# A change to a kernel

A Trainium2 kernel in Tile. Each change is traced through the code before it is run; then its result is given, and at the end why.

## The inputs

From the reference program:

~~~python
D_MODEL = 1024
BATCH = 1
SEQ = 256
DEPTH = 2
N_MIXERS = 2
N_SSM_LAYERS = (DEPTH + 1) // 2
N_ATTN_LAYERS = DEPTH // 2
SSM_WIDTH = D_MODEL
SSM_GROUP = 16
SSM_GROUPS = SSM_WIDTH // SSM_GROUP
SSM_STATE = 64
DT_MIN = 1e-3
DT_MAX = 1e-1
HEAD_DIM = 128
N_HEADS = D_MODEL // HEAD_DIM
ATTN_WIDTH = N_HEADS * HEAD_DIM
ROT_DIM = HEAD_DIM // 4
ROPE_THETA = 500000.0
MOBA_BLOCK = 256
MOBA_TOPK = 3
Q_CHUNK = 128
NORM_EPS = 1e-6
CHUNK = 64
SUB_CHUNK = 16
POOL_WIDTH = 512
POOL_GROUPS = 4
POOL_WINDOWS = (2, 4, 8, 16)
POOL_GROUP_DIM = POOL_WIDTH // POOL_GROUPS
HGRN_HEADS = 4
HGRN_EXPAND = 128
HGRN_HEAD_DIM = 128
HGRN_FORGET = HGRN_HEADS * HGRN_EXPAND
HGRN_INPUT = HGRN_HEADS * HGRN_HEAD_DIM
N_BRANCHES = 2
D_IN = POOL_WIDTH + 2 * HGRN_FORGET + 2 * HGRN_INPUT + N_BRANCHES * D_MODEL
D_FF = 2816
EPS = 1e-6
_drawn_inputs = setup_inputs
def setup_inputs(seed=0):
    out = dict(first_inputs(seed))
    for name, value in second_inputs(seed + 1).items():
        if name != "x":
            out[name + "_2"] = value
    return out
def setup_inputs(seed=0):
    import zlib
    import numpy as np
    out = dict(_drawn_inputs(seed))
    spreads = {}
    factors = {'norm_g': 5.89,
     'ssm_a_re': 8.0,
     'ssm_b_re': 3.524,
     'ssm_b_im': 3.595,
     'ssm_c_re': 3.57,
     'ssm_c_im': 3.528,
     'ssm_b_glu': 8.0,
     'attn_q_gain': 8.0,
     'attn_k_gain': 8.0,
     'lb_logits_2': 183.042,
     'hgrn_norm_2': 192.795,
     'ffn1_norm_2': 8.0,
     'ffn1_w_gate_2': 3.776,
     'ffn1_w_up_2': 3.54,
     'ffn1_w_down_2': 3.532,
     'mix_norm_2': 32.544,
     'pool_scale_2': 64.0,
     'ffn2_norm_2': 8.0,
     'ffn2_w_gate_2': 3.787,
     'ffn2_w_up_2': 3.546,
     'ffn2_w_down_2': 3.543}
    for name, (base, spread) in spreads.items():
        noise = np.random.default_rng([zlib.crc32(name.encode()), seed]).standard_normal(out[name].shape)
        drawn = base * np.exp(spread * noise) if base else spread * noise
        out[name] = __import__('jax').numpy.asarray(drawn.astype(out[name].dtype))
    for name, factor in factors.items():
        out[name] = (out[name] * factor).astype(out[name].dtype)
    return out
~~~

## The kernel

This version passes the check below. Parts that the changes do not touch are left out, as marked.

~~~python
from contextlib import ExitStack
from itertools import islice, zip_longest
import numpy as np
import concourse.bass as bass
import concourse.tile as tile
from concourse import mybir
F32 = mybir.dt.float32
F32R = mybir.dt.float32r
I32 = mybir.dt.int32
U8 = mybir.dt.uint8
AF = mybir.ActivationFunctionType
ALU = mybir.AluOpType
AX = mybir.AxisListType
PSUM = bass.MemoryType.PSUM
P = 128
T = 256
D = 1024
KC = D // P
EPS = 1e-6
NEG = -3.0e38
# ... lines 21 to 26 stand in the diff
        self.nc = tc.nc
        self.const = ctx.enter_context(tc.tile_pool(name="const", bufs=1))
        self.wp = ctx.enter_context(tc.tile_pool(name="wp", bufs=4))
        self.ap = ctx.enter_context(tc.tile_pool(name="ap", bufs=1))
        self.ps = ctx.enter_context(tc.tile_pool(name="ps", bufs=4, space=PSUM))
        self.n = 0
    def name(self, s):
        self.n += 1
        return f"{s}_{self.n}"
    def c(self, shape, name, dtype=F32):
        return self.const.tile(shape, dtype, tag=name, name=name)
    def e(self, shape, name, dtype=F32):
        return self.ap.tile(shape, dtype, tag="e", name=self.name(name), bufs=8)
    def f(self, shape, name, dtype=F32):
        return self.ap.tile(shape, dtype, tag="f", name=self.name(name), bufs=3)
    def t(self, shape, name, dtype=F32):
        return self.ap.tile(shape, dtype, tag="t", name=self.name(name), bufs=6)
    def big(self, shape, name, dtype=F32):
        return self.ap.tile(shape, dtype, tag="big", name=self.name(name), bufs=1)
    def s(self, shape, name, bufs=4):
        return self.ap.tile(shape, F32, tag="s", name=self.name(name), bufs=8)
    def psum(self, tag, shape, name):
        return self.ps.tile(shape, F32, tag=tag, name=self.name(name), bufs=4)
    def raw(self, src, kc, cols):
        raw = self.wp.tile([P, kc, cols], F32, tag="raw", name=self.name("raw"), bufs=3)
        self.nc.sync.dma_start(raw, src.rearrange("(c p) n -> p c n", p=P))
        return raw
    def high(self, raw, kc, cols):
        hi = self.wp.tile([P, kc, cols], F32R, tag="whi", name=self.name("whi"))
        self.nc.scalar.copy(hi, raw)
        return hi
    def low(self, raw, hi, kc, cols):
        lo = self.wp.tile([P, kc, cols], F32R, tag="wlo", name=self.name("wlo"))
# ... lines 60 to 94 stand in the diff
                    self.ready += 1
                yield
# ... lines 97 to 105 stand in the diff
                return self.flush()
            if self.ready > self.taken + 2 - self.held:
                return
            next(self.conv)
    def flush(self):
        while self.lows:
            self.lower()
    def take(self):
        i = self.taken
        while self.ready <= i:
            next(self.conv)
        while self.done <= i:
            self.lower()
        self.taken += 1
        return self.parts[i]
    def slot(self, mm, tasks=(), pe=(), conv=4):
        tasks = list(tasks)
        if conv > 2 and self.ready < self.taken + 2:
            conv += 2
        n = max(len(tasks), 1)
        done = 0
        for i in range(n):
            if i < len(tasks):
                tasks[i]()
            k = conv * (i + 1) // n
            self.convert(k - done)
            done = k
        if conv < 4:
            self.flush()
        pe = sorted(pe, key=lambda x: x[0])
        at = 0
        for _ in mm:
            while pe and pe[0][0] <= at:
                pe.pop(0)[1]()
            at += 1
        for _, f in pe:
            f()
    def products(self, acc, w, x, ks):
        for m in range(2):
            for k in ks:
                sl = slice(m * P, (m + 1) * P)
                self.mm3(acc[:, m], [y[:, k, sl] for y in w], [y[:, k] for y in x], k == 0 and m == 0, k == KC - 1 and m == 1)
                yield
    def rows_of(self, acc, x, w, k0, n, first, last):
        for t in range(2):
            for k in range(n):
# ... lines 152 to 163 stand in the diff
        for _ in self.products(acc, w, x, ks):
            pass
    def split(self, hi, lo, x):
        self.nc.scalar.copy(hi, x)
        self.nc.vector.tensor_tensor(lo, x, hi.bitcast(F32), op=ALU.subtract)
    def split_scaled(self, hi, lo, x, g):
        nc = self.nc
        nc.scalar.activation(hi, x, AF.Copy, scale=g)
        nc.vector.scalar_tensor_tensor(lo, x, g, hi.bitcast(F32), op0=ALU.mult, op1=ALU.subtract)
    def rsqrt(self, x, n):
        y = self.s([P, n], "rs")
        for _ in self.newton(x, y, n):
            pass
        return y
    def newton(self, x, y, n):
        nc = self.nc
        a = self.s([P, n], "ra")
        nc.vector.tensor_scalar(y.bitcast(I32), x.bitcast(I32), -0.5, 1597463007.0, op0=ALU.mult, op1=ALU.add)
        yield
        for _ in range(3):
            nc.vector.tensor_tensor(a, x, y, op=ALU.mult)
            yield
            nc.vector.scalar_tensor_tensor(a, a, -0.5, y, op0=ALU.mult, op1=ALU.mult)
            yield
            nc.vector.scalar_tensor_tensor(y, a, 1.5, y, op0=ALU.add, op1=ALU.mult)
            yield
    def between(self, steps, every):
        for i, _ in enumerate(steps):
            if i % every == every - 1:
                self.convert(1)
    def rows(self, col, blocks):
        ps = self.psum("acc", [P, blocks * P], "row")
        for b in range(blocks):
            self.nc.tensor.matmul(ps[:, b * P:(b + 1) * P], col[:, b:b + 1].broadcast_to([P, P]), self.ident,
                                  start=True, stop=True)
        return ps
def bc2(r):
    return r[:, None, :].broadcast_to([P, 2, T])
class Norm:
    def __init__(self, K, h, g, tag):
        self.K, self.h, self.g, self.tag = K, h, g, tag
        self.tp = {}
        self.ss = K.s([P, 2, 2], "ss")
        self.x = None
    def half(self, hf, t):
        return self.h[:, t, hf * 512:(hf + 1) * 512]
    def leave(self, hf, t, acc):
        hs = self.half(hf, t)
        self.K.nc.vector.tensor_tensor(hs, acc, hs, op=ALU.add)
    def square(self, hf, t):
        K = self.K
        K.nc.scalar.activation(K.t([P, 512], "sq"), self.half(hf, t), AF.Square, accum_out=self.ss[:, t, hf:hf + 1])
    def turn(self, hf, t):
        K = self.K
        for c in range(4):
            if t == 0 and c % 2 == 0:
                self.tp[hf, c // 2] = K.psum(self.tag, [P, 2, 2, P], "tp")
            k = 4 * hf + c
            K.nc.tensor.transpose(self.tp[hf, c // 2][:, c % 2, t], self.h[:, t, k * P:(k + 1) * P], K.ident)
    def parts(self, hf):
        K = self.K
        if self.x is None:
            self.x = [K.e([P, KC, T], n, F32R) for n in ("xghi", "xglo")]
        for i in range(2):
            p = self.tp[hf, i].rearrange("p c t q -> p c (t q)")
            ks = [4 * hf + 2 * i + c for c in range(2)]
            gs = [self.g[:, k:k + 1] for k in ks]
            for c, k in enumerate(ks):
                K.nc.scalar.activation(self.x[0][:, k], p[:, c], AF.Copy, scale=gs[c])
            for c, k in enumerate(ks):
                K.nc.vector.scalar_tensor_tensor(self.x[1][:, k], p[:, c], gs[c], self.x[0][:, k].bitcast(F32),
                                                 op0=ALU.mult, op1=ALU.subtract)
    def done(self, t):
        pass
    def begin(self, per):
        def second():
            self.turn(1, 1)
            self.parts(1)
            for t in range(2):
                self.square(1, t)
        return [(per - 1, lambda: self.turn(1, 0)), (3 * per - 1, second)]
    def col_(self):
        K = self.K
        x = K.s([P, 2], "ms")
        K.nc.vector.tensor_tensor(x, self.ss[:, :, 0], self.ss[:, :, 1], op=ALU.add)
        K.nc.vector.tensor_scalar(x, x, 1.0 / D, EPS, op0=ALU.mult, op1=ALU.add)
        self.col = K.rsqrt(x, 2)
    def half_col(self):
        K = self.K
        self.col05 = K.s([P, 2], "col05")
        K.nc.vector.tensor_scalar(self.col05, self.col, 0.5, None, op0=ALU.mult)
    def rows(self):
        self.ps = self.K.rows(self.col, 2)
    def row_(self):
        K = self.K
        self.R = K.ap.tile([P, T], F32, tag="rstd", name=K.name("rstd"), bufs=2)
        K.nc.vector.tensor_copy(self.R, self.ps)
def row_units(w, c, n=KC):
    return [(4, 512, [(0, w[k * P:(k + 4) * P, c:c + 512])]) for k in range(0, n, 4)]
def out_units(w):
    return row_units(w, 0) + row_units(w, 512)
def out_project(K, get, x, nxt, tasks=(), pe=()):
    for hf in range(2):
        acc = K.pair()
        for kh in range(2):
            if hf and not kh:
                def turned():
                    nxt.turn(0, 1)
                    nxt.parts(0)
                    for t in range(2):
                        nxt.square(0, t)
                pe = [(3, lambda: nxt.turn(0, 0)), (4, turned)]
            K.slot(K.rows_of(acc, x, get(), 4 * kh, 4, kh == 0, kh == 1), tasks, pe)
# ... lines 277 to 307 stand in the diff
        parts[j] = hh[:, 0], hh[:, 1]
    def down(j, w, hf, t):
        for k in range(2):
            c0 = hf * 512
            K.mm3(acc[hf][t], [a[:, k, t * P:(t + 1) * P] for a in parts[j]], [a[:, k, c0:c0 + 512] for a in w],
                  j == 0 and k == 0, j == n - 1 and k == 1)
            yield
# ... lines 315 to 343 stand in the diff
        divide(j)
    K.slot(downs(j - 1, w[0], ((0, 0), (0, 1), (1, 0))), [lambda: gated(j, 0), lambda: gated(j, 1)],
           [(2, lambda: turn(j, 0)), (4, turned)])
    K.held = 1
    w.append(K.take())
    K.slot(downs(j, w[1], ((0, 0), (0, 1))))
    for t in range(2):
        nxt.leave(0, t, acc[0][t])
    def rest():
        yield from down(j - 1, w[0], 1, 1)
        yield from down(j, w[1], 1, 0)
        nxt.leave(1, 0, acc[1][0])
        nxt.parts(0)
        for t in range(2):
            nxt.square(0, t)
        nxt.done(0)
        yield from down(j, w[1], 1, 1)
    K.slot(rest(), [], [(1, lambda: nxt.turn(0, 0)), (2, lambda: nxt.turn(0, 1))], conv=0)
    K.held = 0
    nxt.leave(1, 1, acc[1][1])
    nxt.done(1)
G = 64
NS = 64
CH = 16
L = 4
J = T // L
NPR = G // 2
def ssm(K, x, g, gcol, w_in, a_re, a_im, log_dt, b_re, b_im, c_re, c_im, d_skip, w_glu, rest0, rest1, rest2, w_out, follow):
    nc = K.nc
    V = nc.vector
    ws = []
    def load():
        s = len(ws)
        ws.append(K.raw(w_in[:, s * 256:(s + 1) * 256], KC, 256))
    h = K.h
    prm = K.t([NPR, 3, P], "prm")
    ldt = K.s([NPR, 2], "ldt")
    nc.scalar.dma_start(ldt, log_dt.rearrange("(q g) -> q g", g=2))
# ... lines 382 to 384 left out
    g16 = K.t([2 * KC, P], "norm_g_rows")
    nc.scalar.dma_start(g16, g.rearrange("l (m p) -> (l m) p", p=P))
    nc.sync.dma_start(h[:, 1], x[P:T])
    w0 = K.wp.tile([P, KC, 256], F32, tag="raw", name=K.name("raw"), bufs=3)
    for k in range(0, KC, 4):
        nc.sync.dma_start(w0[:, k:k + 4], w_in[k * P:(k + 4) * P, 0:256].rearrange("(c p) n -> p c n", p=P))
    ws.append(w0)
    raw = K.e([P, 2, 2, NPR, CH], "bc")
    for i, b in enumerate((b_re, b_im)):
        nc.sync.dma_start(raw[:, 0, i], b.rearrange("(q g) p c -> (g p) q c", g=2))
    load()
    cin = K.e([P, 2, KC, 2, NS], "cin")
    for i, c in enumerate((c_re, c_im)):
        nc.sync.dma_start(cin[:, i, :, 0], c.rearrange("(m g) c p -> (g c) m p", m=KC))
    load()
    dsk = K.s([P, KC], "dsk")
# ... lines 401 to 403 left out
    bx = [K.e([P, 2, L, 8, 2 * CH], "bx") for _ in range(4)]
    bps = [K.wp.tile([P, 2, 2, NPR, CH], F32, tag="wlo", name=K.name("bp")) for _ in range(2)]
    bp = [bps[t // 2][:, t % 2] for t in range(L - 1)] + [raw[:, 0]]
    S = K.big([P, 2, NPR, J + 1], "S")
# ... lines 408 to 413 left out
    pt, pd = K.psum("acc", [P, 2, NPR], "pt"), K.psum("ps", [P, NPR], "pd")
    nc.tensor.transpose(pd, prm[:, 2], K.ident[:NPR, :NPR])
    for i in range(2):
        nc.tensor.transpose(pt[:, i], prm[:, i], K.ident[:NPR, :NPR])
# ... lines 418 to 420 left out
    nc.scalar.copy(warm, K.ones)
    xg = K.e([P, KC, T], "xg")
    xps = [K.psum("acc" if 0 < k < 3 else "ps", [P, 2, 2, P], "xp") for k in range(4)]
    for t in range(2):
        for k in range(KC):
            nc.tensor.transpose(xps[k // 2][:, k % 2, t], h[:, t, k * P:(k + 1) * P], K.ident)
        if t == 0:
            gp = K.psum("acc", [P, 2 * KC], "gp")
            nc.tensor.transpose(gp, g16, K.ident[:2 * KC, :2 * KC])
            nc.scalar.copy(gcol.rearrange("p l m -> p (l m)"), gp)
    xps = [x.rearrange("p i t c -> p i (t c)") for x in xps]
    for k in range(KC):
        nc.scalar.activation(xg[:, k], xps[k // 2][:, k % 2], AF.Copy, scale=gcol[:, 0, k:k + 1])
    ss = K.s([P, 2], "ss")
    for t in range(2):
        nc.scalar.activation(K.f([P, D], "sq"), h[:, t], AF.Square, accum_out=ss[:, t:t + 1])
    us = {}
    def proj(s):
        us[s] = K.psum("ps", [P, 2, T], "g")
        for m in range(2):
            for k in range(KC):
                nc.tensor.matmul(us[s][:, m], ws[s][:, k, m * P:(m + 1) * P], xg[:, k], start=k == 0, stop=k == KC - 1)
                yield
    def run(gen, n=None):
        for _ in islice(gen, n):
            pass
    def weave(gen, fill, n=1):
        for _ in gen:
# ... lines 449 to 457 left out
    t0, t1, t2, t3, t4, t5, mag, em, th, r, sn, cm = (new() for _ in range(12))
    ar, ai, fr, nfi, nr, den, nai1 = (new() for _ in range(7))
# ... lines 460 to 464 left out
        V.tensor_tensor(out, a, b, op=op)
    def ts(out, a, s1, s2, op0=ALU.mult, op1=ALU.add):
        V.tensor_scalar(out, a, s1, s2, op0=op0, op1=op1)
    def stt(out, a, s, b, op0=ALU.mult, op1=ALU.add):
        V.scalar_tensor_tensor(out, a, s, b, op0=op0, op1=op1)
# ... lines 470 to 487 left out
    def trig():
# ... lines 489 to 498 left out
        V.tensor_scalar(r, r, 0.5, None, op0=ALU.mult)
# ... lines 500 to 503 left out
        for _ in zip_longest(horner(t4, t3, [(-1.0) ** i / fact[2 * i + 1] for i in range(1, 7)]),
# ... lines 505 to 516 left out
    def powers():
# ... lines 518 to 522 left out
        for _ in zip_longest(magnitude(), trig()):
            pass
# ... lines 525 to 529 left out
    def factors():
# ... lines 531 to 540 left out
        tt(t0, t3, t0, ALU.subtract)
# ... lines 542 to 544 left out
    def squarings():
        wr, wi = ar, ai
        for i in range(4):
# ... lines 548 to 551 left out
            tt(pw[:, 0], t0, t1, ALU.subtract)
# ... lines 553 to 556 left out
    def norm():
        ms, y, a = (K.s([P, 2], x) for x in ("ms", "rs", "ra"))
        V.tensor_scalar(ms, ss, 1.0 / D, EPS, op0=ALU.mult, op1=ALU.add)
# ... lines 560 to 562 left out
        for _ in range(3):
# ... lines 564 to 569 left out
        stat.append(y)
    powers()
    def turn_c(i, m0):
        ct = K.psum("acc", [P, 4, P], "ct")
        for m in range(4):
            nc.tensor.transpose(ct[:, m], cin[:, i, m0 + m], K.ident)
        def evac():
            for gg in range(2):
                s = slice(gg * NS, (gg + 1) * NS)
                nc.scalar.mul(raw[s, 1, i, 4 * m0:4 * m0 + 16],
                              ct[s].rearrange("p m (q g c) -> p (m q) g c", g=2, c=CH)[:, :, gg], 1.0 - 2.0 * i)
        return evac
    def cmul(out, v, zr, zi):
        m1, m2 = (K.f([P, 2, NPR, CH], "m1") for _ in range(2))
        br, bi = (c[:, None, :, None].broadcast_to([P, 2, NPR, CH]) for c in (zr, zi))
        V.tensor_tensor(m1, v, br, op=ALU.mult)
        yield
        V.tensor_tensor(m2, v, bi, op=ALU.mult)
        yield
        V.tensor_tensor(out[:, 0], m1[:, 0], m2[:, 1], op=ALU.subtract)
        yield
        V.tensor_tensor(out[:, 1], m1[:, 1], m2[:, 0], op=ALU.add)
    def spread(dst, src):
        for b in range(4):
            for gg in range(2):
                nc.scalar.activation(dst(b)[:, :, :, gg * CH:(gg + 1) * CH], src[:, :, b * 8:b * 8 + 8], AF.Copy,
                                     scale=own[:, gg:gg + 1])
    def perm(ap):
        return ap.rearrange("p (j t) -> p t j", t=L)
    u = K.e([P, KC, L, J], "u")
# ... lines 600 to 602 left out
    vt = [K.wp.tile([P, 2, 2, L, P], F32, tag="whi", name=K.name("vt")) for _ in range(4)]
    def turn_b(m):
        for i in range(2):
            vp = K.psum(("acc", "ps")[m // 4], [P, L, P], "vp")
            for t in range(L):
                nc.tensor.transpose(vp[:, t], bx[m // 2][:, i, t, 4 * (m % 2):4 * (m % 2) + 4].rearrange("p q c -> p (q c)"),
                                    K.ident)
                yield
            nc.scalar.copy(vt[m // 2][:, m % 2, i], vp)
    def step(out, a, v, add):
        w, n = v.shape[2:]
        m1, m2 = (K.t([P, 2, w, n], "m") if n > 1 else K.s([P, 2, w, n], "m") for _ in range(2))
        br, bi = (c[:, :, :, None].broadcast_to([P, 2, w, n]) for c in (a[:, 0:2], a[:, 2:4]))
        V.tensor_tensor(m1, v, br, op=ALU.mult)
# ... lines 617 to 621 left out
    def drive(hf):
        vq = [K.psum("acc", [P, 4, 2, J], "vq") for _ in range(4)]
        for m in range(4):
            for i in range(2):
                for t in range(L):
                    for q in range(4):
                        s = slice(32 * q, 32 * q + 32)
# ... lines 629 to 631 left out
    def settle(hf, vq, q, i):
# ... lines 633 to 635 left out
        else:
            nc.scalar.copy(dst, vq[q][:, :, i])
    def level(b, i, out, v):
        ps = slice(8 * b, 8 * b + 8)
        o = S[:, :, ps, out]
        return step(o, apow[i][:, :, ps], S[:, :, ps, v], o)
    def pre4(b):
        return level(b, 1, slice(2, None, 2), slice(1, None, 2))
    def pre8(b):
        return level(b, 2, slice(4, None, 4), slice(2, None, 4))
# ... lines 646 to 649 left out
    def post8(b):
        return level(b, 2, slice(2, J, 4), slice(0, J, 4))
    def post4(b):
        return level(b, 1, slice(1, J, 2), slice(0, J, 2))
    def kernels(hf):
        kps = K.psum("ps", [P, 4, L, 2 * CH], "kps")
# ... lines 656 to 668 left out
    def within(m):
        b = m // 2
        for d in range(L):
            for q in range(4):
                s = slice(32 * q, 32 * q + 32)
# ... lines 674 to 685 left out
    def silu(s):
        zz = z[:, 2 * (s - 4):2 * (s - 4) + 2]
        nc.scalar.activation(zz, zz, AF.Silu)
    def parts_high(b):
        nc.scalar.copy(yhi[:, 2 * b:2 * b + 2], yf[:, 2 * b:2 * b + 2])
    def parts_low(b):
        s = slice(2 * b, 2 * b + 2)
        V.tensor_tensor(ylo[:, s], yf[:, s], yhi[:, s].bitcast(F32), op=ALU.subtract)
# ... lines 694 to 697 left out
    def unit_raw():
        s = len(wr)
        if s < 4:
            wr.append(K.raw(w_glu[:, s * 256:(s + 1) * 256], KC, 256))
        elif s < 8:
            k = (s % 2) * 512
            wr.append(K.raw(w_out[k:k + 512, (s - 4) // 2 * 512:(s - 4) // 2 * 512 + 512], 4, 512))
        else:
            wr.append(None)
            K.load()
    def unit_high():
        s = len(wh)
        wh.append(K.high(wr[s], *((KC, 256) if s < 4 else (4, 512))))
    def unit_low():
        s = len(wl)
        wl.append(K.low(wr[s], wh[s], *((KC, 256) if s < 4 else (4, 512))))
        unit_raw()
    wr, wh, wl = [], [], []
    load()
    spread(lambda b: bx[b][:, :, 3], bp[3])
    nc.scalar.copy(cin[:, :, :, 1], cin[:, :, :, 0])
    nm = norm()
# ... lines 720 to 722 left out
    load()
    rp = K.rows(stat[0], 2)
    R = K.ap.tile([P, T], F32, tag="rstd", name=K.name("rstd"), bufs=2)
# ... lines 726 to 741 left out
    load()
    evac_u(2)
    cur, nxt = raw[:, 1], raw[:, 0]
# ... lines 745 to 752 left out
    cp = [K.wp.tile([P, 2, L, 8, 2 * CH], F32, tag="wlo", name=K.name("cp")) for _ in range(4)]
# ... lines 754 to 768 left out
    for m in range(4, KC):
        run(p3, 2)
        run(turn_b(m))
    load()
# ... lines 773 to 783 left out
    load()
# ... lines 785 to 789 left out
    skip = K.t([P, KC, 2 * CH], "skip")
    V.tensor_tensor(skip, K.eye32[:, None, :].broadcast_to([P, KC, 2 * CH]),
                    dsk[:, :, None].broadcast_to([P, KC, 2 * CH]), op=ALU.mult)
    kt = K.e([P, KC, L, 2 * CH], "kt")
    ch = chain()
    for hf in range(2):
# ... lines 796 to 801 left out
    yps = [K.psum("acc", [P, 2, L, J], "yps") for _ in range(4)]
    for m in range(KC):
        within(m)
    z = K.e([P, KC, L, J], "z")
# ... lines 806 to 808 left out
    y = K.e([P, KC, L, J], "y")
    yf = y.rearrange("p m t j -> p m (t j)")
    zf = z.rearrange("p m t j -> p m (t j)")
    yhi, ylo = K.e([P, KC, T], "yhi", F32R), K.e([P, KC, T], "ylo", F32R)
    for _ in range(3):
# ... lines 814 to 834 left out
    ohi, olo = K.e([P, KC, T], "ohi", F32R), K.e([P, KC, T], "olo", F32R)
    acc = [K.psum("ps", [P, 2, T], "g") for _ in range(2)]
    def some(s, a, b, ks, first=False, last=False):
        for m in range(2):
            for k in ks:
                nc.tensor.matmul(acc[s][:, m], a[s][:, k, m * P:(m + 1) * P], b[:, k], start=first and m == 0 and k == 0,
                                 stop=last and m == 1 and k == KC - 1)
    for s in range(2):
        some(s, wh, yhi, range(6), first=True)
# ... lines 844 to 848 left out
    for s in range(2):
        some(s, wl, yhi, range(8), last=True)
    ts = []
    def sigmoid(s):
        ts.append(K.t([P, 2, T], "gl"))
        for m in range(2):
            nc.scalar.activation(ts[s][:, m], acc[s][:, m], AF.Sigmoid, bias=b_glu[:, 2 * s + m:2 * s + m + 1])
    def multiply(s):
        ms = slice(2 * s, 2 * s + 2)
        V.tensor_tensor(ts[s], ts[s], yf[:, ms], op=ALU.mult)
        V.tensor_tensor(ts[s], ts[s], zf[:, ms], op=ALU.mult)
    def divide(s):
        ms = slice(2 * s, 2 * s + 2)
        o = [x[:, ms].rearrange("p m (j t) -> p m t j", t=L) for x in (ohi, olo)]
        K.split(*o, ts[s].rearrange("p m (t j) -> p m t j", t=L))
# ... lines 864 to 870 left out
    for s in range(2):
        divide(s)
    unit_high()
    unit_low()
    K.logits = rest2()
    for s in range(2, 4):
        acc.append(K.psum("ps", [P, 2, T], "g"))
        for ks in (range(6), range(6, 8)):
            K.gemm_part(acc[s], (wh[s], wl[s]), (yhi, ylo), ks)
        sigmoid(s)
        multiply(s)
        divide(s)
    for _ in range(2):
        unit_high()
        unit_low()
    ahead = follow()
    last = iter(list(zip(wh[4:], wl[4:])))
    K.held = 4
    def get():
        K.held -= 1
        return next(last)
    out_project(K, get, (ohi, olo), ahead)
    return ahead
H = 8
RH = 16
def rope_tables(K, cos_sin, gain, name):
# ... lines 897 to 899 left out
    col = K.c([P, 1], name + "c")
    G.dma_start(col, gain.rearrange("(p o) -> p o", o=1))
    G.memset(col[0:2 * RH], 1.0)
    tab = K.c([P, 2, 2, 2, RH], name + "t")
    for cs in range(2):
        for half in range(2):
            G.tensor_tensor(tab[:, cs, half], cos_sin[:, cs], gb[:, half][:, None, :].broadcast_to([P, 2, RH]), op=ALU.mult)
    return tab, col
def attention_units(w_in, w_out):
    return ([u for s in range(6) for u in row_units(w_in, s * 512)] +
            [(KC, 256, [(0, w_in[:, s * 256:(s + 1) * 256])]) for s in range(12, 16)] + out_units(w_out))
def attention(K, h, norm, q_rope, k_rope, nxt):
    nc = K.nc
    V = nc.vector
    qk = K.big([P, 2, 2, D], "qk")
# ... lines 915 to 917 left out
    v = K.e([P, 2, D], "v")
# ... lines 919 to 921 left out
    scale = float(P) ** -0.5
    acc, ss, rs, m, tp = {}, {}, {}, {}, {}
# ... lines 924 to 932 left out
    def scales(p):
        if p == 0:
            V.tensor_tensor(c2, norm.col, norm.col, op=ALU.mult)
            V.tensor_scalar(c2, c2, 1.0 / P, None, op0=ALU.mult)
        rs[p] = K.s([P, 2, 4], "rs")
        def steps():
# ... lines 939 to 943 left out
            V.tensor_tensor(rs[p], rs[p], norm.col[:, :, None].broadcast_to([P, 2, 4]), op=ALU.mult)
        K.between(steps(), 3)
    def copies(p):
        hv = heads(p)
        for i in range(4):
            nc.scalar.activation(hv[:, 0, i], acc[p][0][:, i * P:(i + 1) * P], AF.Copy, scale=rs[p][:, 0, i:i + 1])
            V.tensor_scalar(hv[:, 1, i], acc[p][1][:, i * P:(i + 1) * P], rs[p][:, 1, i:i + 1], None, op0=ALU.mult)
    def rope(p):
# ... lines 952 to 954 left out
        def tb(cs, half):
            return tab[:, cs, half][:, :, None, :].broadcast_to([P, 2, 4, RH])
        mm = K.t([P, 4, 2, 4, RH], "m")
        V.tensor_tensor(mm[:, 0], x1, tb(0, 0), op=ALU.mult)
        V.tensor_tensor(mm[:, 1], x2, tb(1, 1), op=ALU.mult)
        V.tensor_tensor(mm[:, 2], x2, tb(0, 1), op=ALU.mult)
        V.tensor_tensor(mm[:, 3], x1, tb(1, 0), op=ALU.mult)
        V.tensor_tensor(x1, mm[:, 0], mm[:, 1], op=ALU.subtract)
        V.tensor_tensor(x2, mm[:, 2], mm[:, 3], op=ALU.add)
    def turn(p, i):
        hv = heads(p)
        tp[p, i] = K.psum("acc", [P, 2, 2, P], "tp")
        for j in range(2):
            for t in range(2):
                nc.tensor.transpose(tp[p, i][:, j, t], hv[:, t, 2 * i + j], K.ident)
    def turned(p, i):
        hh = 4 * (p % 2) + 2 * i
        dst, (_, gain) = ((qT, q_rope), (kT, k_rope))[p // 2]
# ... lines 973 to 990 left out
    def divide(hp):
        p, su = pp[hp]
        V.reciprocal(su, su)
        for i in range(2):
            for j, sl in enumerate((slice(0, P), slice(P, 3 * P))):
                V.tensor_scalar(p[:, i, sl], p[:, i, sl], su[:, i, j:j + 1], None, op0=ALU.mult)
# ... lines 997 to 1028 left out
    def merge(s):
        sl = slice(2 * s, 2 * s + 2)
        V.tensor_tensor(z[:, sl], z[:, sl], kT[:, sl], op=ALU.mult)
        K.split(o2[0][:, sl], o2[1][:, sl], z[:, sl])
    tasks = [[] for _ in range(17)]
# ... lines 1034 to 1036 left out
    def first(s, f, *a):
        tasks[s].insert(0, lambda: f(*a))
    def mm(s, place, f, *a):
# ... lines 1040 to 1081 left out
    for s in range(16):
        if s < 12:
            if s % 2 == 0:
                acc[s // 2] = K.pair()
            mm = K.rows_of(acc[s // 2], norm.x, K.take(), 4 * (s % 2), 4, s % 2 == 0, s % 2 == 1)
        else:
            acc["z", s - 12] = K.psum("ps", [P, 2, T], "z")
            mm = K.products(acc["z", s - 12], K.take(), norm.x, range(KC))
        K.slot(mm, tasks[s], pe[s], conv=2 if s == 0 else 1 if s == 15 else 4)
# ... lines 1091 to 1093 left out
PAD = 16
def lower_bounds(K, lg, out):
    nc = K.nc
    V = nc.vector
# ... lines 1098 to 1118 left out
    V.tensor_scalar(omb, omb, 0.0, None, op0=ALU.max)
# ... lines 1120 to 1124 left out
        V.tensor_scalar(z, x, 0.0, LARGE, op0=ALU.is_le, op1=ALU.mult)
# ... lines 1126 to 1128 left out
def hybrid_units(w_in, w_pool, w_hgrn, w_out):
    def cols(*cs):
# ... lines 1131 to 1134 left out
def hybrid(K, h, norm, pool_w, pool_scale, lb, bounds, hgrn_norm, nxt):
    nc = K.nc
    V = nc.vector
    work = K.e([P, HH * 3 * P + 2 * T], "at")
    at = work[:, 0:HH * 3 * P].rearrange("p (h t) -> p h t", h=HH)
# ... lines 1140 to 1153 left out
    acc, zz, E, lv, ops, st, rp = {}, {}, {}, {}, {}, {}, {}
    pool, hn, pl, m2, tp = {}, {}, {}, {}, {}
    def pair(hp):
        return slice(2 * hp, 2 * hp + 2)
    def flat(t, hp):
        return t[:, pair(hp)].rearrange("p h t -> p (h t)")
# ... lines 1160 to 1162 left out
        V.tensor_tensor(dst, acc[s], bc2(norm.R), op=ALU.mult)
# ... lines 1164 to 1170 left out
        nc.scalar.activation(out, out, AF.Exp, scale=-1.0)
# ... lines 1172 to 1178 left out
    def forgot(hp):
        z, l = zz[hp]
        ks = k[:, pair(hp)]
        V.scalar_tensor_tensor(ks, z, 0.0, l, op0=ALU.max, op1=ALU.add)
        V.scalar_tensor_tensor(l, z, 0.0, l, op0=ALU.min, op1=ALU.subtract)
        nc.scalar.activation(ks, ks, AF.Exp, scale=-1.0)
        if lb is not None:
            for i in range(2):
                hd = 2 * hp + i
                la, lc, _ = (lb[:, j, hd:hd + 1] for j in range(3))
# ... lines 1189 to 1202 left out
    def blocks(hp):
        return at[:, pair(hp)].rearrange("p h (b t) -> p h b t", t=P)[:, :, 0::2]
    def same(hp):
        lv[hp, 0] = ps = K.psum("acc", [P, 2, 2, P], "lv")
        for i in range(4):
            sl = slice(i * P, (i + 1) * P)
# ... lines 1209 to 1222 left out
    def level(hp, n):
# ... lines 1224 to 1226 left out
        for i in range(4):
            o = ps[:, i // 2, i % 2]
            if n < 5:
                sl = slice(i * P, (i + 1) * P)
# ... lines 1231 to 1235 left out
    def put(hp, n):
        ps, dst = lv[hp, n], blocks(hp)
# ... lines 1238 to 1244 left out
    def exponents64(hp):
        e, e2 = E[hp, 6] = K.t([P, 2 * T], "E"), K.t([P, 2 * T], "E2")
        b4, ev, e2v = (t.rearrange("p (h c s) -> p h c s", h=2, c=4) for t in (flat(b, hp), e, e2))
        def last(c):
# ... lines 1249 to 1254 left out
        hv, bh = halves(e, None, 64), halves(b, hp, 64)
# ... lines 1256 to 1304 left out
    def gate(hp):
        sl = pair(hp)
# ... lines 1307 to 1312 left out
    def gate_low(hp):
        sl = pair(hp)
        V.tensor_tensor(hn[0][:, 1, sl], osb[:, sl], hn[0][:, 0, sl].bitcast(F32), op=ALU.subtract)
    def window(i):
# ... lines 1317 to 1325 left out
        more = K.f([P, 3 - i, PAD + T], "ws") if i < 3 else None
        sh = w // 2
        def add(dst, g0, g1):
            a = prev[:, g0:g1]
            V.tensor_add(dst[:, :, w - 1:], a[:, :, w - 1:], a[:, :, w - 1 - sh:PAD + T - sh])
# ... lines 1331 to 1338 left out
    def mixed(i):
# ... lines 1340 to 1360 left out
    def turn(c, t):
        for k in range(4):
            if t == 0 and k % 2 == 0:
                tp[c, k // 2] = K.psum("acc", [P, 2, 2, P], "tpm")
            nc.tensor.transpose(tp[c, k // 2][:, k % 2, t], gt[:, 0, t, (4 * c + k) * P:(4 * c + k + 1) * P], K.ident)
# ... lines 1366 to 1371 left out
    tasks = [[] for _ in range(23)]
# ... lines 1373 to 1375 left out
    def mm(s, place, f, *a):
# ... lines 1377 to 1379 left out
    do(2, norm.row_, key=0)
    extra = 0 if lb is None else 1
# ... lines 1382 to 1388 left out
    for hp, slots in when.items():
# ... lines 1390 to 1434 left out
    tasks = [[f for _, f in sorted(t, key=lambda x: x[0])] for t in tasks]
    K.held = 1
    ws = [K.take() for _ in range(2)]
    for s in range(2):
        acc[s] = K.psum("ps", [P, 2, T], "g")
    for s, ks in enumerate((range(4), range(4, KC))):
        K.slot((x for i in range(2) for x in K.products(acc[i], ws[i], norm.x, ks)), tasks[s], pe[s] + (norm.begin(2) if s == 0 else []),
               conv=2 if s == 0 else 4)
    K.held = 0
# ... lines 1444 to 1448 left out
        elif s in (4, 5) or s > 9:
# ... lines 1450 to 1457 left out
class Final(Norm):
    def __init__(self, K, h, g, out):
        super().__init__(K, h, None, "ps")
        self.out = out
        self.g = K.f([P, D], "gf")
        K.nc.gpsimd.dma_start(self.g, g.rearrange("(o d) -> o d", o=1).broadcast_to([P, D]))
    def turn(self, hf, t):
        pass
    def parts(self, hf):
        pass
    def done(self, t):
        K, nc = self.K, self.K.nc
# ... lines 1470 to 1475 left out
        col = K.rsqrt(x, 1)
# ... lines 1477 to 1479 left out
        for hf, q in enumerate((nc.scalar, nc.sync)):
            q.dma_start(self.out[t * P:(t + 1) * P, hf * 512:(hf + 1) * 512], o[:, hf * 512:(hf + 1) * 512])
def constants():
# ... lines 1483 to 1485 left out
    for n in range(6):
        s = 1 << n
        first = (p // s) % 2 == 0
# ... lines 1489 to 1491 left out
    half = 16
# ... lines 1493 to 1502 left out
def body(tc, I, out, ctx):
    K = Core(tc, ctx)
    nc = K.nc
    K.causal = I["k_causal"]
    K.ident = K.c([P, P], "ident")
    nc.sync.dma_start(K.ident, I["k_ident"])
    K.h = h = K.c([P, 2, D], "h")
    K.ones = K.c([P, 2], "ones")
    nc.vector.memset(K.ones, 1.0)
    K.eye32 = K.c([P, 32], "eye32")
    K.eye32_in = I["k_eye32"]
    col = {}
    def rest0():
        n = sum(ROWS.values())
        rows = K.t([n, P], "rowsin")
        at = 0
        for name, m in ROWS.items():
            src = I[name].rearrange("l (m p) -> (l m) p", p=P) if len(I[name].shape) == 2 else I[name].rearrange("(m p) -> m p", p=P)
# ... lines 1521 to 1523 left out
    def rest1(rows):
        n = sum(ROWS.values())
        ps = K.psum("acc", [P, n], "rows")
        K.nc.tensor.transpose(ps, rows, K.ident[:n, :n])
        cols = K.c([P, n], "cols")
        nc.vector.tensor_copy(cols, ps)
        at = 0
# ... lines 1531 to 1535 left out
        K.masks = K.c([P, 7, P], "masks", U8)
        mf = K.f([P, 7, P], "mf")
        K.rope = K.c([P, 2, 2, 16], "rope")
        K.inv = K.c([P, 4, PAD], "inv")
# ... lines 1540 to 1542 left out
        K.qr = rope_tables(K, K.rope, I["attn_q_gain"][0], "qr")
        K.kr = rope_tables(K, K.rope, I["attn_k_gain"][0], "kr")
        lg = K.c([P, 2, HH], "lg")
        nc.gpsimd.dma_start(lg, I["lb_logits_2"].rearrange("l (h d) -> d l h", d=P))
        K.bounds = K.c([P, 3, HH], "lbt")
# ... lines 1548 to 1552 left out
    units = []
# ... lines 1554 to 1562 left out
    def norm(i):
# ... lines 1564 to 1596 left out
~~~

## The check

Each version is built for the chip and then run in the instruction-level simulator with its race detector on. The run must end, and the outputs must be finite and agree with the reference within bounds. A version can fail by a data race, a semaphore race, a deadlock, NaN or inf, wrong values, a read of memory that it has not written, or a refusal by the build. The simulator fills memory that was never written with NaN and refuses most reads of bytes that still belong to an earlier tile. Tile gives a tile its slot at its first write; tiles of one tag take their slots in the order in which the code first writes them, while other ready work may be reordered; a deadlock over slots is found when the kernel is built. The race detector takes semaphore waits and drains, with what follows from them, as order. Queue order serves between TensorE's matmuls and transposes, except in the row-tile case below; on another engine it does not order a compute instruction's write after an earlier compute instruction's read, whatever the distance. It also counts as data races, when nothing orders them, two engines on one PSUM bank and 32-partition quadrant, reads included; two matmuls from different row tiles of one tiling mode into one bank and quadrant; and two Pool instructions in which different Q7 cores both read or both write the same 16 partitions, the cores being counted from each operand's start partition. A wait on an engine's compute instruction covers its earlier compute instructions. Most reads of SBUF or PSUM bytes last written under another tensor's name are refused, padding included.

## Change 1, to the kernel above

~~~diff
--- before.py
+++ after.py
@@ -21,6 +21,38 @@
 LARGE = -1.0e30
 QUARTERS = 4
 LAG = 2
+ROOM = {"raw": 3, "e": 4}
+class Unit:
+    def __init__(self, kc, cols, src=None, tag="raw", frees=("raw",)):
+        self.kc, self.cols, self.src, self.tag, self.frees = kc, cols, src, tag, frees
+        self.sum = self.raw = self.extra = None
+        self.need = -1
+    def place(self, loads):
+        if self.src is not None:
+            loads.append((self.kc, self.cols, self.src, self.tag))
+            self.need = len(loads) - 1
+            if self.sum is None:
+                self.raw = self.need
+    def buffer(self, K):
+        return (self.extra if self.raw is None else K.raws[self.raw]).rearrange("p c n -> p (c n)")
+class Quad(list):
+    def __init__(self, b):
+        f = [Unit(4, 512, s, "e", ()) for s in (b[0][0], b[1][0], b[0][1], b[1][1])]
+        f += [Unit(4, 512, None, "e", ()) for _ in range(3)]
+        super().__init__(f)
+        f[2].sum = f[3].sum = ()
+        self[0].place = self.place
+    def place(self, loads):
+        n = len(loads)
+        f = self
+        for u in f[:4]:
+            loads.append((u.kc, u.cols, u.src, u.tag))
+            u.src = None
+        for u, need, raw, sub, frees in zip(f, (n, n + 1, n + 2, n + 3, n + 3, n + 3, n + 3),
+                                            (n, n + 1, n, None, n + 2, n + 1, n + 3),
+                                            (None, None, (n + 2, n), (n + 3, n), (n + 3, n + 2), (n + 1, f[3]), None),
+                                            (0, 0, 0, 1, 1, 1, 1)):
+            u.need, u.raw, u.sum, u.frees = need, raw, sub, ("e",) * frees
 class Core:
     def __init__(self, tc, ctx):
         self.tc = tc
@@ -60,35 +92,61 @@
         self.nc.vector.tensor_tensor(lo, raw, hi.bitcast(F32), op=ALU.subtract)
         return lo
     def plan(self, units):
-        self.units = units
+        self.units = [u if isinstance(u, Unit) else Unit(*u) for u in units]
+        self.loads = []
+        for u in self.units:
+            u.place(self.loads)
         self.raws, self.parts, self.lows = [], [], []
+        self.live = {"raw": 0, "e": 0}
         self.taken = self.ready = self.done = self.held = 0
         self.conv = self.converting()
     def load(self):
         n = len(self.raws)
-        if n >= len(self.units):
-            self.raws.append(None)
-            return
-        kc, cols, srcs = self.units[n]
-        raw = self.wp.tile([P, kc, cols], F32, tag="raw", name=self.name("raw"), bufs=3)
+        if n >= len(self.loads):
+            return False
+        kc, cols, srcs, tag = self.loads[n]
+        if self.live[tag] >= ROOM[tag]:
+            return False
+        self.live[tag] += 1
+        if tag == "raw":
+            raw = self.wp.tile([P, kc, cols], F32, tag="raw", name=self.name("raw"), bufs=3)
+        else:
+            raw = self.e([P, kc, cols], "quad")
         for c, src in srcs:
             self.nc.sync.dma_start(raw[:, :, c:c + src.shape[1]], src.rearrange("(c p) n -> p c n", p=P))
         self.raws.append(raw)
+        return True
+    def add(self, i, half):
+        if i < len(self.units) and self.units[i].sum is not None:
+            u = self.units[i]
+            while len(self.raws) <= u.need:
+                assert self.load()
+            if u.raw is None and half == 0:
+                u.extra = self.big([P, u.kc, u.cols], "mixed")
+            sl = slice(half * 1024, half * 1024 + 1024)
+            a, b = (self.flat(x)[:, sl] for x in u.sum)
+            self.nc.vector.tensor_tensor(u.buffer(self)[:, sl], a, b, op=ALU.subtract)
+    def flat(self, x):
+        return x.buffer(self) if isinstance(x, Unit) else self.raws[x].rearrange("p c n -> p (c n)")
     def converting(self):
-        for i, (kc, cols, _) in enumerate(self.units):
-            while len(self.raws) <= max(i, 2):
-                self.load()
-            raw = self.raws[i].rearrange("p c n -> p (c n)")
-            hi, lo = (self.wp.tile([P, kc, cols], F32R, tag=t, name=self.name(t)) for t in ("whi", "wlo"))
+        while len(self.raws) < 3:
+            assert self.load()
+        for i, u in enumerate(self.units):
+            while len(self.raws) <= u.need:
+                assert self.load()
+            hi, lo = (self.wp.tile([P, u.kc, u.cols], F32R, tag=t, name=self.name(t)) for t in ("whi", "wlo"))
             self.parts.append((hi, lo))
             hf, lf = (x.rearrange("p c n -> p (c n)") for x in (hi, lo))
-            n = kc * cols // QUARTERS
+            n = u.kc * u.cols // QUARTERS
             for q in range(QUARTERS):
+                if q % 2 == 0:
+                    self.add(i + q // 2, 1 - q // 2)
+                raw = u.buffer(self)
                 sl = slice(q * n, (q + 1) * n)
                 self.nc.scalar.copy(hf[:, sl], raw[:, sl])
                 if q % 2:
                     sl = slice((q - 1) * n, (q + 1) * n)
-                    self.lows.append((lf[:, sl], raw[:, sl], hf[:, sl], q == QUARTERS - 1))
+                    self.lows.append((lf[:, sl], raw[:, sl], hf[:, sl], u if q == QUARTERS - 1 else None))
                 if len(self.lows) > LAG:
                     self.lower()
                 if q == QUARTERS - 1:
@@ -97,9 +155,12 @@
     def lower(self):
         out, raw, hi, last = self.lows.pop(0)
         self.nc.vector.tensor_tensor(out, raw, hi.bitcast(F32), op=ALU.subtract)
-        if last:
+        if last is not None:
             self.done += 1
-            self.load()
+            for tag in last.frees:
+                self.live[tag] -= 1
+            while self.load():
+                pass
     def convert(self, n):
         for _ in range(n):
             if self.ready >= len(self.units):
@@ -152,12 +213,12 @@
                 sl = slice(t * P, (t + 1) * P)
                 self.mm3(acc[t], [y[:, k0 + k, sl] for y in x], [y[:, k] for y in w], first and k == 0, last and k == n - 1)
                 yield
-    def mm3(self, out, a, b, start, stop):
+    def mm3(self, out, a, b, start, stop, more=False):
         nc = self.nc
         (ah, al), (bh, bl) = a, b
-        nc.tensor.matmul(out, ah, bh, start=start, stop=False)
-        nc.tensor.matmul(out, ah, bl, start=False, stop=False)
-        nc.tensor.matmul(out, al, bh, start=False, stop=stop)
+        nc.tensor.matmul(out, ah, bh, start=start, stop=False, skip_group_check=more)
+        nc.tensor.matmul(out, ah, bl, start=False, stop=False, skip_group_check=more)
+        nc.tensor.matmul(out, al, bh, start=False, stop=stop, skip_group_check=more)
     def pair(self, tag="ps", name="p"):
         return [self.psum(tag, [P, 512], name) for _ in range(2)]
     def gemm_part(self, acc, w, x, ks):
@@ -277,31 +338,47 @@
             tasks = pe = ()
         for t in range(2):
             nxt.leave(hf, t, acc[t])
+BLOCKS = (1, 1, 1, 2, 1, 2, 1, 1, 1)
 def ffn_units(w_gate, w_up, w_down):
-    n = w_gate.shape[1] // 256
-    out = []
-    for j in range(n):
+    def quarter(j, k):
         cs = slice(j * 256, (j + 1) * 256)
-        out += [(4, 512, [(0, w_gate[k * P:(k + 4) * P, cs]), (256, w_up[k * P:(k + 4) * P, cs])]) for k in (0, 4)]
-        if j >= 1:
-            out.append((2, D, [(0, w_down[(j - 1) * 256:j * 256, :])]))
-    return out + [(2, D, [(0, w_down[(n - 1) * 256:n * 256, :])])]
+        return [(0, w_gate[k * P:(k + 4) * P, cs]), (256, w_up[k * P:(k + 4) * P, cs])]
+    out, j, due = [], 0, []
+    assert sum(BLOCKS) == w_gate.shape[1] // 256 and BLOCKS[:2] == BLOCKS[-2:] == (1, 1)
+    for b in BLOCKS:
+        down = [(2, D, [(0, w_down[d * 256:(d + 1) * 256, :])]) for d in due]
+        if b == 1:
+            out += [(4, 512, quarter(j, k)) for k in (0, 4)] + down
+        else:
+            f = Quad([[quarter(j + i, k) for i in range(2)] for k in (0, 4)])
+            out += f[:4] + down[:1] + f[4:5] + down[1:] + f[5:]
+        due = list(range(j, j + b))
+        j += b
+    return out + [(2, D, [(0, w_down[d * 256:(d + 1) * 256, :])]) for d in due]
 def ffn(K, h, norm, n, nxt):
     nc = K.nc
     V = nc.vector
-    p, hid, tp, parts, act = {}, {}, {}, {}, {}
+    p, hid, tp, parts = {}, {}, {}, {}
     acc = []
-    def gated(j, t):
-        if t == 0:
-            act[j], hid[j] = K.t([P, 2, 256], "act"), K.t([P, 2, 256], "hid")
-        nc.scalar.activation(act[j][:, t], p[j][t][:, 0:256], AF.Silu, scale=norm.col[:, t:t + 1])
-        V.scalar_tensor_tensor(hid[j][:, t], p[j][t][:, 256:512], norm.col05[:, t:t + 1], act[j][:, t], op0=ALU.mult,
-                               op1=ALU.mult)
+    ahead = [([], []) for _ in range(3)]
+    def slot(mm, tasks=(), pe=(), **kw):
+        t, x = ahead.pop(0)
+        ahead.append(([], []))
+        K.slot(mm, t + list(tasks), x + list(pe), **kw)
+    def then(i, *tasks, pe=()):
+        ahead[i][0].extend(tasks)
+        ahead[i][1].extend(pe)
+    def gated(j, t, src=None):
+        s = p[j][t] if src is None else src
+        o = K.t([P, 512], "hid") if src is None or src is p.get((j, t)) else src
+        a, hid[j, t] = o[:, 0:256], o[:, 256:512]
+        nc.scalar.activation(a, s[:, 0:256], AF.Silu, scale=norm.col[:, t:t + 1])
+        V.scalar_tensor_tensor(hid[j, t], s[:, 256:512], norm.col05[:, t:t + 1], a, op0=ALU.mult, op1=ALU.mult)
     def turn(j, t):
-        if t == 0:
+        if j not in tp:
             tp[j] = K.psum("ps", [P, 2, 2, P], "tph")
         for k in range(2):
-            nc.tensor.transpose(tp[j][:, k, t], hid[j][:, t, k * P:(k + 1) * P], K.ident)
+            nc.tensor.transpose(tp[j][:, k, t], hid[j, t][:, k * P:(k + 1) * P], K.ident)
     def divide(j):
         hh = K.f([P, 2, 2, T], "hh", F32R)
         K.split(hh[:, 0], hh[:, 1], tp[j].rearrange("p k t c -> p k (t c)"))
@@ -315,29 +392,115 @@
     def downs(j, w, order=((0, 0), (0, 1), (1, 0), (1, 1))):
         for hf, t in order:
             yield from down(j, w, hf, t)
-    wait = []
-    for j in range(n):
+    sums = {}
+    def x_(hf, t):
+        return [a[:, 4 * hf:4 * hf + 4, t * P:(t + 1) * P] for a in norm.x]
+    def whole():
+        sums["f"] = K.big([P, 2, KC, T], "xs")
+        for hf in range(2):
+            ks = slice(4 * hf, 4 * hf + 4)
+            V.tensor_tensor(sums["f"][:, 0, ks], norm.x[0][:, ks].bitcast(F32), norm.x[1][:, ks].bitcast(F32), op=ALU.add)
+    def blocks():
+        f = sums["f"][:, 0]
+        f = [[f[:, 4 * hf:4 * hf + 4, t * P:(t + 1) * P] for hf in range(2)] for t in range(2)]
+        s = sums["f"][:, 1].rearrange("p (i k) (t q) -> p i (k t) q", i=4, q=P)
+        s = [s[:, i] for i in range(4)]
+        return f, s
+    def mix(i):
+        f, s = blocks()
+        a, b, op = ((f[1][0], f[1][1], ALU.add), (s[0], f[0][0], ALU.subtract), (f[0][0], f[1][0], ALU.subtract),
+                    (f[0][1], s[1], ALU.subtract))[i]
+        V.tensor_tensor(s[i], a, b, op=op)
+    def mixed_high():
+        sums["x"] = [K.e([P, 4, 4, P], n, F32R) for n in ("xshi", "xslo")]
+        nc.scalar.copy(sums["x"][0].rearrange("p i k q -> p (i k q)"), sums["f"][:, 1].rearrange("p c t -> p (c t)"))
+    def mixed_low():
+        hi, lo = (x.rearrange("p i k q -> p (i k q)") for x in sums["x"])
+        V.tensor_tensor(lo, sums["f"][:, 1].rearrange("p c t -> p (c t)"), hi.bitcast(F32), op=ALU.subtract)
+    def s_(i):
+        return [a[:, i] for a in sums["x"]]
+    def form(out, a, first=False):
+        w = K.take()
+        for k in range(4):
+            K.mm3(out, [y[:, k] for y in a], [y[:, k] for y in w], first and k == 0, k == 3, not first)
+            yield
+    def eight(j, due):
         p[j] = K.pair()
         for kh in range(2):
-            tasks, pe = wait, []
-            wait = []
+            tasks, pe = [], []
             if j == 0 and kh == 0:
                 pe = norm.begin(1)
             elif j == 0:
                 tasks = [norm.col_, norm.half_col]
-            elif j == 1 and kh == 0:
-                tasks = [lambda: gated(0, 0), lambda: gated(0, 1)]
-                pe = [(5, lambda: turn(0, 0)), (7, lambda: turn(0, 1))]
-                wait = [lambda: divide(0)]
-            K.slot(K.rows_of(p[j], norm.x, K.take(), 4 * kh, 4, kh == 0, kh == 1), tasks, pe,
-                   conv=2 if j == 0 and kh == 0 else 4)
-        if j == 1:
-            acc = [K.pair("acc", "acc") for _ in range(2)]
-        if 1 <= j < n - 1:
-            K.slot(downs(j - 1, K.take()), [lambda: gated(j, 0), lambda: gated(j, 1)],
-                   [(3, lambda: turn(j, 0)), (5, lambda: turn(j, 1))])
-            wait = [lambda j=j: divide(j)]
+            slot(K.rows_of(p[j], norm.x, K.take(), 4 * kh, 4, kh == 0, kh == 1), tasks, pe,
+                 conv=2 if j == 0 and kh == 0 else 4)
+        places = (3, 5) if due else (5, 7)
+        then(0, lambda: gated(j, 0), lambda: gated(j, 1), pe=[(x, lambda t=t: turn(j, t)) for t, x in enumerate(places)])
+        then(1, lambda: divide(j))
+    def seven(j, due):
+        a, b, c = (K.psum("ps", [P, 512], "p") for _ in range(3))
+        c11, u2 = K.t([P, 512], "hid"), K.t([P, 512], "hid")
+        c22 = K.t([P, 512], "hid")
+        def sum11():
+            V.tensor_tensor(c11, c11, b, op=ALU.add)
+            gated(j, 0, c11)
+        def sum22():
+            V.tensor_tensor(c22, c22, a, op=ALU.add)
+            gated(j + 1, 1, c22)
+        def sum12():
+            V.tensor_tensor(u2, u2, c, op=ALU.add)
+            gated(j + 1, 0, u2)
+        def sum21():
+            p[j, 1] = a
+            gated(j, 1, a)
+        slot(form(a, x_(0, 0), first=True))
+        then(0, lambda: nc.scalar.copy(c11, a))
+        slot(form(b, x_(1, 0), first=True))
+        then(0, sum11)
+        slot(form(c, s_(0), first=True))
+        then(0, lambda: nc.scalar.copy(c22, c))
+        slot(form(a, s_(1)))
+        then(0, lambda: nc.scalar.copy(u2, a))
+        w = K.take()
+        K.held = 1
+        if len(due) == 1:
+            slot(downs(due[0], w, ((0, 0), (0, 1))))
+        else:
+            slot(downs(due[0], w))
+            K.held = 0
+        slot(form(a, s_(2)))
+        then(0, sum22)
+        if len(due) == 1:
+            slot(downs(due[0], w, ((1, 0), (1, 1))))
+            K.held = 0
+        else:
+            slot(downs(due[1], K.take()))
+        slot(form(a, x_(1, 1)))
+        then(0, sum21)
+        slot(form(c, s_(3)))
+        then(0, sum12, pe=[(2, lambda: turn(j, 0)), (2, lambda: turn(j, 1)), (4, lambda: turn(j + 1, 1)),
+                           (6, lambda: turn(j + 1, 0))])
+        then(1, lambda: divide(j), lambda: divide(j + 1))
+    j, due = 0, []
+    for b in BLOCKS[:-1]:
+        if b == 1:
+            eight(j, due)
+            if j == 0:
+                then(1, whole)
+            elif j == 1:
+                acc = [K.pair("acc", "acc") for _ in range(2)]
+                then(0, lambda: mix(0), lambda: mix(1))
+                then(1, lambda: mix(2), lambda: mix(3), mixed_high, mixed_low)
+            for d in due:
+                slot(downs(d, K.take()))
+        else:
+            seven(j, due)
+        due = list(range(j, j + b))
+        j += b
     j = n - 1
+    eight(j, due)
+    ahead[0] = ([], [])
+    ahead[1] = ([], [])
     w = [K.take()]
     def turned():
         turn(j, 1)
~~~

### Trace

1. Hunks in order.
 - `Unit`, `Quad`, `ROOM`: weight units, and a seven-unit group over four loads in tag "e".
 - `plan`, `load`, `add`, `converting`: loads decoupled from units. Sums are made in place, or in a "big" tile `mixed`.
 - `lower`: returns `live` counts and loads in a loop.
 - `mm3`: gains `skip_group_check`.
 - `ffn_units` and `BLOCKS`: order of units.
 - `ffn`: deferred tasks in `ahead`; `act` and `hid` share one "t" tile; `xs` in "big"; `xshi`/`xslo` in "e"; `eight` and `seven`.

2. Are the seven products right? Loads n..n+3 are B11, B21, B12, B22.
 - Units: f0=B11, f1=B21, f2=B12-B11=T1 into buffer n, f3=B22-T1=T2 into `mixed`, f4=B22-B12=T3 into n+2, f5=B21-T2=-T4 into n+1, f6=B22.
 - `mix`: s0=A21+A22, s1=s0-A11, s2=A11-A21, s3=A12-s1.
 - Bank a: A11·B11, then +s1·T2 (copied to u2), then +s2·T3, then -A22·T4, which is C21. C11=P1+b. C22=c22(P5)+a after s2. C12=u2+c after +s3·B22.
 - These are Winograd's identities, so the algebra closes.

3. Does an in-place sum overwrite bytes that a queued low half still reads? `LAG` is 2.
 - After f0 the list holds at most f0a, f0b. At f1 q=1, f1a is appended and f0a is popped.
 - At f1 q=2, `add(f2, 0)` writes elements 0:1024 of n; f0b reads 1024:2048. At f1 q=3, f0b is popped; f2 q=0 then writes 1024:2048.
 - f5 writes n+1 long after f1's lows. f4 writes n+2, whose only earlier reader is f2's sum. n+3 is never overwritten before f6. Emitted order is right, and Tile orders the rest.

4. Do the `assert self.load()` lines hold? In ffn, units 0..7 are loads 0..7, f0..f3 are units 8..11 on loads 8..11, d2 is unit 12 on load 12, f4..f6 are units 13..15, and units 16..19 are loads 13..16.
 - Load 7 needs load 4's buffer returned. Unit 4's last low pops at unit 5 q=3, and the loop then issues 8..11.
 - The second group's loads 17..20 follow load 16, issued when unit 16 is done; f6 (unit 15) is done before, so `live["e"]` is 0.
 - `frees` returns one "e" on each of f3..f6, four in all.

5. Can tag "e" (8 slots) lock? Live inside ffn: `norm.x` 2, quad 4, `xshi`/`xslo` 2, which is exactly 8.
 - Quad loads come when unit 4 is done. `convert` stops at `ready > taken + 2`, so unit 4 needs at least two ffn takes, after the previous section's out-projection. Its tiles are read out earlier in the code.
 - The second group's four slots come from the first four, whose readers all precede. The next norm's `x` is first written in `rest`, after the last use of `xshi` and of the quads. Whether hidden code keeps another "e" tile alive is not printed.
 - Each tile is 2048 fp32 per partition, the tag's present size.

6. Tag "big" has one slot. `xs` is 4096 fp32, as `qk` is; `S` is 4160.
 - `whole` runs in `eight(1)` kh=1 and `mixed_low` in `eight(2)` kh=0, when unit 5 is taken. `mixed` is first written while unit 10 converts, later than that with at most three units of lead. The second `mixed` follows f5's read of the first. No cycle.

7. PSUM tag "ps", 4 slots, at the exit of `seven(3)`. In `eight(5)` kh=0 the first writes are p5[0], tp3 (place 2), p5[1] (fifth product), tp4 (place 4).
 - tp2 and b are free by then, a is released by `sum21` one slot earlier, and c by `sum12`, a task emitted before the products. All releases precede. tp5 comes after `divide(3)` and `divide(4)` in kh=1. Closed.

8. Does `form(a, s_(1))` accumulate? It issues `start=False` into bank a after a stop. The Trainium skill's PSUM page says a matmul without the first flag adds where the bit is set, and that the last flag changes nothing. No other tile shares bank a, so no start clears it. Reads of a between groups (`nc.scalar.copy(c11, a)`, `u2`, `sum22`) are emitted before the next group's first product.

9. Tag "f" has 3 slots, and in the last ffn `Final.g` may hold one. hh3 and hh4 are then both live, and hh5 is written in the slot of `downs(4)`. `downs(3)`, emitted earlier, frees hh3's slot. At the end hh9 and hh10 take two. No wait points forward.

10. Tag "t" has 6: c11, c22, u2, and a fresh tile in `gated(j, 1, a)` because `src is p.get((j, t))`. The next `hid` pair makes 6. For c11 both halves are updated in place at equal addresses.

11. Weight buffers, 4 each of whi and wlo. With `held = 1` and w at index i, the slot after f4's take allows `ready` up to i+4, so indices i..i+3 are four. `form` takes lazily, which only lowers the lead.

12. Task order. `eight(0)` without a due puts `gated` in `eight(1)` kh=0 and `divide(0)` with `whole` in kh=1. The second half of `norm.x` is written by then through `norm.begin(1)`. `eight(10)`'s deferred tasks are cleared, and the closing `K.slot` calls `gated(j, …)` itself. `downs` order: 0, 1, 2, (3, 4), 5, (6, 7), 8, 9, 10, matching the unit order.

13. Operands. `sum22` and `gated` have one PSUM input each. `xshi` and `xslo` are written as F32R by `scalar.copy` and VectorE. `"p (i k) (t q) -> p i (k t) q"` merges strides 256 and 128, and flat order agrees with `(c t)`. In `whole`, `bitcast(F32)` reads written bytes. Each `add` has both inputs at partition 0, so no quadrant mismatch arises.

14. Weighing: no certain fault was met. The riskiest new access is the in-place write of T1 over B11, closed by `if len(self.lows) > LAG` popping f0's halves in time. Remaining doubts are the exact fill of "e" and the extra rounding of seven products, which fp32 hi/lo splitting should keep small. The forecast is that it passes.

Verdict before the run: it passes the check (chance of passing: 77 in 100).

### Result

The version passed the check. It also gave the right result on a Trainium2 chip.

## Why change 1 passed

A near version deadlocked:

~~~text
DeadlockException: Deadlock detected!
Tile raw_475_3750 (needed by I-3751, InstDMACopy from kernel.py::116) is waiting for a slot of tag 'raw' of pool 'wp' (bufs=3); all of that tag's slots are held by raw_426_3425, raw_437_3500, raw_444_3543.
Tile mixed_458_3631 (needed by I-3632, InstTensorTensor from kernel.py::128) is waiting for a slot of tag 'big' of pool 'ap' (bufs=1); all of that tag's slots are held by xs_449_3583.
If the tiles on a line above must be live at the same time, raise bufs= for their tag or give some of them another tag.
  line 1756, in kernel: with tile.TileContext(nc) as tc, ExitStack() as ctx:
~~~

From that version to this one (the hunks that bear on the fault; 4 others are left out):

~~~diff
--- before.py
+++ after.py
@@ -339,5 +339,5 @@
         for t in range(2):
             nxt.leave(hf, t, acc[t])
-BLOCKS = (1, 1, 2, 1, 2, 1, 1, 1, 1)
+BLOCKS = (1, 1, 1, 2, 1, 2, 1, 1, 1)
 def ffn_units(w_gate, w_up, w_down):
     def quarter(j, k):
~~~

The tight place is the one-slot tag "big" (`bufs=1`). `whole` writes `xs` there, `mixed_low` reads it last, and `add` then writes `mixed` for the fourth unit of a `Quad`. The rule comes from the code and the message: `mixed` gets the slot only when every reader of `xs` is done.

`BLOCKS = (1, 1, 1, 2, 1, 2, 1, 1, 1)` keeps it right. Units 8 to 11 are the first quad's loaded units, so `mixed` is first written in quarter 2 of unit 10. `if self.ready > self.taken + 2 - self.held` lets unit 10 convert only once eight units are taken, at `downs(1, …)`. `mixed_low` is emitted in `eight(2)` kh=0, with six taken.

With `(1, 1, 2, 1, 2, 1, 1, 1, 1)` the quad is units 5 to 8, and `mixed` is written in quarter 2 of unit 7, allowed from five taken. That is the slot of `downs(0, …)`, while `mixed_low` waits for the following slot, that of the first `form`. The message shows the result: `mixed_458_3631` waits for 'big', held by `xs_449_3583`. Likely I-3632 stands ahead of the remaining reads of `xs` in VectorE's order, and the low parts behind it keep the three 'raw' slots that `raw_475_3750` needs. The build found it, so nothing of that version reached a chip.

The trace in hindsight. The forecast was right. Step 6 decided it: it put `mixed_low` at the take of unit 5 and the first write of `mixed` in unit 10's conversion, and used the lead that `convert` allows. Recounted, that is six units taken against at least eight.

Step 14 names the write of T1 over B11 as the riskiest access; the near run points instead to the order that step 6 closed. Step 5 left open, in left-out code, whether another "e" tile stays alive; the built and passing version settles that, and the doubt about rounding within the check's bounds. The chip run also gave the right result.

To carry over. When a look-ahead conversion writes a tile into a one-slot tag, count from the take limit the earliest slot in which that write can be emitted, and compare it with the slot that emits the old tile's last read. Repeat the count when the order of the blocks changes.
